# Operand sums of the second gate/up weight pair moved from GpSimd to VectorE in the opening group of the fast matrix product

A Trainium2 kernel in raw Bass, reviewed for correctness before it was run.

## The reference

~~~python
import math
import jax, jax.numpy as jnp
from jax import lax
import numpy as np
D_MODEL = 1024
BATCH = 1
SEQ = 1024
DEPTH = 1
DEC_BATCH = 8
DEC_SEQ = 8
PAST_LEN = 2048
PAGE_SIZE = 128
N_HEADS = 8
NOPE_DIM = 64
ROPE_DIM = 32
V_HEAD = 64
Q_LORA = 384
KV_LORA = 256
ATTN_WIDTH = N_HEADS * V_HEAD
CONV_CH = 512
CONV_K = 31
IN_WIDTH = Q_LORA + KV_LORA + ROPE_DIM + 2 * CONV_CH
MIX_WIDTH = ATTN_WIDTH + CONV_CH
D_FF = ((8 * D_MODEL // 3 + 255) // 256) * 256
PLE_DIM = 256
ROPE_THETA = 10000.0
Q_BLOCK = 128
EPS = 1e-6
NEG_INF = -1e30
SCALE = 1.0 / math.sqrt(NOPE_DIM + ROPE_DIM)
kernel_name = "hymba_conformer_mla_decoder_step"
F32 = jnp.float32
def rms_norm(x, g):
    xf = x.astype(F32)
    y = xf * lax.rsqrt(jnp.mean(xf * xf, axis=-1, keepdims=True) + EPS)
    return (y * g.astype(F32)).astype(x.dtype)
def layer_norm(x, g, b):
    xf = x.astype(F32)
    mu = jnp.mean(xf, axis=-1, keepdims=True)
    var = jnp.mean(jnp.square(xf - mu), axis=-1, keepdims=True)
    y = (xf - mu) * lax.rsqrt(var + EPS) * g.astype(F32) + b.astype(F32)
    return y.astype(x.dtype)
def rope_tables(pos):
    inv = 1.0 / (ROPE_THETA ** (jnp.arange(0, ROPE_DIM, 2, dtype=F32) / ROPE_DIM))
    ang = pos.astype(F32)[:, None] * inv[None, :]
    return jnp.cos(ang), jnp.sin(ang)
def apply_rope(x, cos, sin):
    x1, x2 = jnp.split(x.astype(F32), 2, axis=-1)
    return jnp.concatenate([x1 * cos - x2 * sin, x2 * cos + x1 * sin], axis=-1).astype(x.dtype)
def mixer_inputs(h, pos, lp):
    z = h @ lp["w_in"]
    c_q, c_kv, k_pe, u = jnp.split(z, [Q_LORA, Q_LORA + KV_LORA, Q_LORA + KV_LORA + ROPE_DIM], axis=-1)
    c_q = rms_norm(c_q, lp["q_lora_norm"])
    q = (c_q @ lp["w_uq"]).reshape(*c_q.shape[:-1], N_HEADS, NOPE_DIM + ROPE_DIM)
    cos, sin = rope_tables(pos)
    q_nope = rms_norm(q[..., :NOPE_DIM], lp["q_nope_norm"])
    q_pe = apply_rope(rms_norm(q[..., NOPE_DIM:], lp["q_pe_norm"]), cos[:, None], sin[:, None])
    c_kv = rms_norm(c_kv, lp["kv_norm"])
    k_pe = apply_rope(rms_norm(k_pe, lp["k_pe_norm"]), cos, sin)
    return q_nope, q_pe, c_kv, k_pe, u
def expand_kv(c_kv, lp):
    k_nope = (c_kv @ lp["w_uk"]).reshape(*c_kv.shape[:-1], N_HEADS, NOPE_DIM)
    k_nope = rms_norm(k_nope, lp["k_nope_norm"])
    v = (c_kv @ lp["w_uv"]).reshape(*c_kv.shape[:-1], N_HEADS, V_HEAD)
    return k_nope, v
def attn_scores(q_nope, q_pe, k_nope, k_pe):
    s = jnp.einsum("bqhd,bkhd->bhqk", q_nope, k_nope).astype(F32)
    s = s + jnp.einsum("bqhr,bkr->bhqk", q_pe, k_pe).astype(F32)
    return s * SCALE
def attend_prompt(q_nope, q_pe, c_kv, k_pe, lp):
    B, T = q_nope.shape[:2]
    k_nope, v = expand_kv(c_kv, lp)
    kpos = jnp.arange(T)
    def block(i):
        s0 = i * Q_BLOCK
        qn = lax.dynamic_slice_in_dim(q_nope, s0, Q_BLOCK, axis=1)
        qp = lax.dynamic_slice_in_dim(q_pe, s0, Q_BLOCK, axis=1)
        sc = attn_scores(qn, qp, k_nope, k_pe)
        qpos = s0 + jnp.arange(Q_BLOCK)
        sc = jnp.where(kpos[None, :] <= qpos[:, None], sc, NEG_INF)
        p = jax.nn.softmax(sc, axis=-1)
        return jnp.einsum("bhqk,bkhd->bqhd", p.astype(v.dtype), v)
    o = lax.map(block, jnp.arange(T // Q_BLOCK))
    return jnp.moveaxis(o, 0, 1).reshape(B, T, ATTN_WIDTH)
def online_update(carry, sc, v):
    m, l, acc = carry
    m_new = jnp.maximum(m, jnp.max(sc, axis=-1))
    alpha = jnp.exp(m - m_new)
    p = jnp.exp(sc - m_new[..., None])
    l = l * alpha + jnp.sum(p, axis=-1)
    acc = acc * alpha[..., None] + jnp.einsum("bhqk,bkhd->bhqd", p, v.astype(F32))
    return (m_new, l, acc)
def attend_sample(q_nope, q_pe, c_kv, k_pe, cache_ckv, cache_kpe, page_table, layer, lp):
    Bd, Tq = q_nope.shape[:2]
    init = (jnp.full((Bd, N_HEADS, Tq), NEG_INF, F32),
            jnp.zeros((Bd, N_HEADS, Tq), F32),
            jnp.zeros((Bd, N_HEADS, Tq, V_HEAD), F32))
    def page_step(carry, pages):
        ckv = cache_ckv[layer, pages]
        kpe = cache_kpe[layer, pages]
        k_nope, v = expand_kv(ckv.astype(q_nope.dtype), lp)
        sc = attn_scores(q_nope, q_pe, k_nope, kpe.astype(q_pe.dtype))
        return online_update(carry, sc, v), None
    carry, _ = lax.scan(page_step, init, page_table.T)
    k_nope, v = expand_kv(c_kv, lp)
    sc = attn_scores(q_nope, q_pe, k_nope, k_pe)
    idx = jnp.arange(Tq)
    sc = jnp.where(idx[None, :] <= idx[:, None], sc, NEG_INF)
    m, l, acc = online_update(carry, sc, v)
    o = (acc / l[..., None]).astype(q_nope.dtype)
    return jnp.transpose(o, (0, 2, 1, 3)).reshape(Bd, Tq, ATTN_WIDTH)
def conv_mixer(u, conv_state, lp):
    a, g = jnp.split(u, 2, axis=-1)
    glu = a * jax.nn.sigmoid(g)
    xc = jnp.concatenate([conv_state.astype(glu.dtype), glu], axis=1)
    y = lax.conv_general_dilated(xc, lp["conv_w"][:, None, :].astype(glu.dtype), (1,), "VALID",
                                 dimension_numbers=("NWC", "WIO", "NWC"),
                                 feature_group_count=CONV_CH) + lp["conv_b"]
    y = jax.nn.silu(layer_norm(y, lp["conv_ln_g"], lp["conv_ln_b"]))
    return y, xc[:, -(CONV_K - 1):]
def layer_forward(x, pe, pos, conv_state, attend, lp):
    h = rms_norm(x, lp["norm_mix"])
    q_nope, q_pe, c_kv, k_pe, u = mixer_inputs(h, pos, lp)
    attn = attend(q_nope, q_pe, c_kv, k_pe)
    conv, new_conv = conv_mixer(u, conv_state, lp)
    mix = jnp.concatenate([rms_norm(attn, lp["norm_out_attn"]), rms_norm(conv, lp["norm_out_conv"])], axis=-1)
    x = x + mix @ lp["w_out"]
    h = rms_norm(x, lp["norm_ffn"])
    x = x + (jax.nn.silu(h @ lp["w_gate"]) * (h @ lp["w_up"])) @ lp["w_down"]
    x = x + jax.nn.sigmoid(rms_norm(x, lp["norm_ple"]) @ lp["w_ple_gate"]) * (pe @ lp["w_ple_proj"])
    return x, c_kv, k_pe, new_conv
def setup_inputs(seed: int = 0) -> dict:
    key = jax.random.key(seed)
    ks = iter(jax.random.split(key, 48))
    def nrm(shape, scale=1.0):
        return jax.random.normal(next(ks), shape, F32) * scale
    def gain(n):
        return 1.0 + nrm((DEPTH, n), 0.05)
    n_pages = PAST_LEN // PAGE_SIZE
    n_used = DEC_BATCH * n_pages
    n_pool = n_used + n_used // 4
    page_table = jax.random.permutation(next(ks), n_pool)[:n_used].reshape(DEC_BATCH, n_pages).astype(jnp.int32)
    return {
        "x_prompt": nrm((BATCH, SEQ, D_MODEL)),
        "x_sample": nrm((DEC_BATCH, DEC_SEQ, D_MODEL)),
        "cache_ckv": nrm((DEPTH, n_pool, PAGE_SIZE, KV_LORA)),
        "cache_kpe": nrm((DEPTH, n_pool, PAGE_SIZE, ROPE_DIM)),
        "state_conv": nrm((DEPTH, DEC_BATCH, CONV_K - 1, CONV_CH), 0.5),
        "page_table": page_table,
        "p_prompt": nrm((DEPTH, BATCH, SEQ, PLE_DIM)),
        "p_sample": nrm((DEPTH, DEC_BATCH, DEC_SEQ, PLE_DIM)),
        "norm_mix": gain(D_MODEL),
        "w_in": nrm((DEPTH, D_MODEL, IN_WIDTH), D_MODEL ** -0.5),
        "q_lora_norm": gain(Q_LORA),
        "w_uq": nrm((DEPTH, Q_LORA, N_HEADS * (NOPE_DIM + ROPE_DIM)), Q_LORA ** -0.5),
        "kv_norm": gain(KV_LORA),
        "w_uk": nrm((DEPTH, KV_LORA, N_HEADS * NOPE_DIM), KV_LORA ** -0.5),
        "w_uv": nrm((DEPTH, KV_LORA, N_HEADS * V_HEAD), KV_LORA ** -0.5),
        "q_nope_norm": gain(NOPE_DIM),
        "k_nope_norm": gain(NOPE_DIM),
        "q_pe_norm": gain(ROPE_DIM),
        "k_pe_norm": gain(ROPE_DIM),
        "conv_w": nrm((DEPTH, CONV_K, CONV_CH), CONV_K ** -0.5),
        "conv_b": nrm((DEPTH, CONV_CH), 0.02),
        "conv_ln_g": gain(CONV_CH),
        "conv_ln_b": nrm((DEPTH, CONV_CH), 0.02),
        "norm_out_attn": gain(ATTN_WIDTH),
        "norm_out_conv": gain(CONV_CH),
        "w_out": nrm((DEPTH, MIX_WIDTH, D_MODEL), MIX_WIDTH ** -0.5),
        "norm_ffn": gain(D_MODEL),
        "w_gate": nrm((DEPTH, D_MODEL, D_FF), D_MODEL ** -0.5),
        "w_up": nrm((DEPTH, D_MODEL, D_FF), D_MODEL ** -0.5),
        "w_down": nrm((DEPTH, D_FF, D_MODEL), D_FF ** -0.5),
        "norm_ple": gain(D_MODEL),
        "w_ple_gate": nrm((DEPTH, D_MODEL, D_MODEL), D_MODEL ** -0.5),
        "w_ple_proj": nrm((DEPTH, PLE_DIM, D_MODEL), PLE_DIM ** -0.5),
    }
def reference(x_prompt, x_sample, cache_ckv, cache_kpe, state_conv, page_table, p_prompt, p_sample,
              norm_mix, w_in, q_lora_norm, w_uq, kv_norm, w_uk, w_uv, q_nope_norm, k_nope_norm,
              q_pe_norm, k_pe_norm, conv_w, conv_b, conv_ln_g, conv_ln_b, norm_out_attn, norm_out_conv,
              w_out, norm_ffn, w_gate, w_up, w_down, norm_ple, w_ple_gate, w_ple_proj):
    B, T = x_prompt.shape[:2]
    Bd, Tq = x_sample.shape[:2]
    pos_prompt = jnp.arange(T)
    pos_sample = PAST_LEN + jnp.arange(Tq)
    zero_conv = jnp.zeros((B, CONV_K - 1, CONV_CH), x_prompt.dtype)
    xp, xs = x_prompt, x_sample
    ckv_p, kpe_p, conv_p, ckv_s, kpe_s, conv_s = [], [], [], [], [], []
    for i in range(DEPTH):
        lp = {
            "norm_mix": norm_mix[i], "w_in": w_in[i], "q_lora_norm": q_lora_norm[i], "w_uq": w_uq[i],
            "kv_norm": kv_norm[i], "w_uk": w_uk[i], "w_uv": w_uv[i], "q_nope_norm": q_nope_norm[i],
            "k_nope_norm": k_nope_norm[i], "q_pe_norm": q_pe_norm[i], "k_pe_norm": k_pe_norm[i],
            "conv_w": conv_w[i], "conv_b": conv_b[i], "conv_ln_g": conv_ln_g[i], "conv_ln_b": conv_ln_b[i],
            "norm_out_attn": norm_out_attn[i], "norm_out_conv": norm_out_conv[i], "w_out": w_out[i],
            "norm_ffn": norm_ffn[i], "w_gate": w_gate[i], "w_up": w_up[i], "w_down": w_down[i],
            "norm_ple": norm_ple[i], "w_ple_gate": w_ple_gate[i], "w_ple_proj": w_ple_proj[i],
        }
        att_p = lambda qn, qp, ckv, kpe, lp=lp: attend_prompt(qn, qp, ckv, kpe, lp)
        att_s = lambda qn, qp, ckv, kpe, lp=lp, i=i: attend_sample(qn, qp, ckv, kpe, cache_ckv, cache_kpe,
                                                                   page_table, i, lp)
        xp, c1, k1, v1 = layer_forward(xp, p_prompt[i], pos_prompt, zero_conv, att_p, lp)
        xs, c2, k2, v2 = layer_forward(xs, p_sample[i], pos_sample, state_conv[i], att_s, lp)
        ckv_p.append(c1); kpe_p.append(k1); conv_p.append(v1)
        ckv_s.append(c2); kpe_s.append(k2); conv_s.append(v2)
    return (xp, xs, jnp.stack(ckv_p), jnp.stack(kpe_p), jnp.stack(conv_p),
            jnp.stack(ckv_s), jnp.stack(kpe_s), jnp.stack(conv_s))
_drawn_inputs = setup_inputs
def setup_inputs(seed=0):
    import zlib
    import numpy as np
    out = dict(_drawn_inputs(seed))
    spreads = {}
    factors = {'q_pe_norm': 6.385,
     'conv_ln_b': 5.203,
     'norm_ple': 8.0,
     'q_nope_norm': 4.556,
     'k_nope_norm': 3.422}
    for name, (base, spread) in spreads.items():
        noise = np.random.default_rng([zlib.crc32(name.encode()), seed]).standard_normal(out[name].shape)
        drawn = base * np.exp(spread * noise) if base else spread * noise
        out[name] = __import__('jax').numpy.asarray(drawn.astype(out[name].dtype))
    for name, factor in factors.items():
        out[name] = (out[name] * factor).astype(out[name].dtype)
    return out
~~~

## The kernel before

This version passed the check below.

Parts that the change does not touch are left out, as marked.

~~~python
from contextlib import ExitStack, contextmanager
import numpy as np
import concourse.bass as bass
from concourse import mybir
P = 128
DM = 1024
SEQ = 1024
NSEQ, TQ = 8, 8
NS = NSEQ * TQ
PAST, PAGE = 2048, 128
NPAGE = PAST // PAGE
NH, DN, DR, DV = 8, 64, 32, 64
DQ = DN + DR
QL, KL = 384, 256
CC, CK = 512, 31
HIST = CK - 1
INW = QL + KL + DR + 2 * CC
DFF = 2816
PLE = 256
EPS = 1e-6
SCALE = 1.0 / float(np.sqrt(np.float32(DN + DR)))
NEG = -1e30
TILES = SEQ // P
NT = TILES + 1
NTOK = SEQ + NS
KC = DM // P
LC = KL // P
CCH = CC // P
HALF = 512
GROUPS = DFF // (2 * P)
KT = DFF // P // 2
DN_PRODUCTS = ["P1", "P6", "P7", "P5", "P4", "P3", "P2"]
DN_SAMPLE = {"P1": 0, "P2": 0, "P3": 1}
DN_STEPS = [step for p in DN_PRODUCTS for k in range(KT) for step in
            [(p, k)] + ([("B12", k)] if p == "P3" and k in (0, 2, 4, 6, 8) else []) + ([("B12", k + 1)] if p == "P3" and k == KT - 2 else [])]
DN_LEFT = {"P1": 0, "P2": 1, "P4": 2, "P5": 3, "P6": 4, "P7": 5, "P3": 6}
DN_RIGHT = {"P5": 0, "P7": 1, "P4": 2, "P6": 3}
DN_PLAIN = {"P1": (0, 0), "B12": (0, 1), "P2": (1, 0), "P3": (1, 1)}
DN_BANKS = {p: ((6, 7, 2, 5), (3, 4, 1, 0))[i % 2] for i, p in enumerate(DN_PRODUCTS)}
DN_S_BANK = {"P1": 0, "P3": 6, "P2": 3}
DN_ADDS = {"P1": [(0, 0), (0, 1), (1, 0), (1, 1)], "P6": [(0, 1), (1, 0), (1, 1)], "P7": [(1, 0), (1, 1)], "P5": [(0, 1), (1, 1)],
           "P4": [(1, 0)], "P3": [(0, 1)], "P2": [(0, 0)]}
DN_TILES = [(p, t) for p in DN_PRODUCTS for t in (["s"] if p in DN_SAMPLE else []) + list(range(4))]
DN_EVAC = {tile: i + 1 for i, tile in enumerate(DN_TILES)}
DN_DONE = {tile: i + 1 for i, tile in enumerate(tile for tile in DN_TILES if tile[1] != 3)}
DN_RING, DN_LEAD = 6, 3
STEPS = TILES * NH // 2
SPLITS = [(0, -1), (0, 1), (1, -1), (1, 1), (0, 0), (1, 0)]
SPLIT_FOR = {(1, 0): 2, (0, 0): 5, (1, 1): 4, (0, 1): 6}
PART_PAGES = (0, 4, 8)
STAT_PAGES = ((0, 4), (4, 8), (8, 12), (12, 14), (14, 16))
NSTAT = len(STAT_PAGES)
FIRST_TAP_PAGES = (0, 1, 2, 4, 5, 6, 8, 9, 10, 12, 13, 14)
TAP_PAGES = (4, 6, 8, 9, 9, 9, 10, 13, 14)
PART_LOADS = (4 * 16, (4 + NPAGE) * 16, 8 * 16)
HT = 64
NHT = NTOK // HT
PAIRS = DFF // P
TH = NTOK // 2
TC = TH // 2
KH = KC // 2
GATE_LOADS = 64
SUM_PARTS = {"a": (0, 224), "b": (224, 352), "c": (352, 480), "d": (480, TH)}
PARTS = {"A": (0, TC), "B": (TC, TH)}
PRODUCTS = ["P1", "P2", "P6", "P5", "P7", "P3", "P4"]
NP = len(PRODUCTS)
LEFT = {"P1": "A11", "P6": "S2", "P2": "A12", "P5": "S1", "P7": "S3", "P3": "S4", "P4": "A22"}
RIGHT = {"P1": "B11", "P6": "T2", "P2": "B21", "P5": "T1", "P7": "T3", "P3": "B22", "P4": "T4"}
PRODUCT_BANK = {"P1": 0, "P2": 2, "P6": 4, "P5": 6, "P7": 0, "P3": 2, "P4": 4}
FIRST_PRODUCTS = [(0, "P1"), (0, "P2"), (1, "P1"), (1, "P2"), (0, "P3"), (0, "P6"), (0, "P5"), (0, "P7"), (0, "P4"),
                  (1, "P6"), (1, "P5"), (1, "P7"), (1, "P3"), (1, "P4")]
FIRST_LEFT = [(0, "A11"), (0, "A12"), (0, "S2"), (1, "A11"), (1, "A12"), (0, "S4"), (0, "S1"), (0, "S3"), (0, "A22"),
              (1, "S2"), (1, "S1"), (1, "S3"), (1, "S4"), (1, "A22")]
FIRST_RESULTS = [(0, "C11"), (1, "C11"), (0, "U2"), (0, "V5"), (0, "C22"), (0, "U3"), (0, "C12"), (0, "C21"),
                 (1, "U2"), (1, "V5"), (1, "C22"), (1, "U3"), (1, "C12"), (1, "C21")]
RESULTS = ["C11", "U2", "V5", "C22", "U3", "C12", "C21"]
FIRST_SUMS = [(0, "S3"), (0, "S1"), (0, "S2"), (0, "S4"), (1, "S3"), (1, "S1"), (1, "S2"), (1, "S4")]
HIGH_B = ["B11A", "B11B", "B21A", "B21B", "B22A", "T1A", "T2A", "B22B", "T2B", "T1B", "T3A", "T3B", "T4A", "T4B"]
B_DVE = ["low B11A", "low B11B", "low B21A", "T1a", "T2a", "T3a", "T4a", "low B21B", "T1b", "T2b", "T3b",
         "T1c", "T2c", "T3c", "low T1A", "low B22A", "T1d", "T2d", "T3d", "low B22B", "T4b", "low T2A", "T4c", "T4d", "low T2B",
         "low T1B", "low T3A", "low T3B", "low T4A", "low T4B"]
LATW = QL + KL + DR
LAT = QL // P + LC
ZCOLS = ((0, QL), (QL, KL + DR))
GBLOCKS = [(0, 256), (256, 384), (640, 448)]
GTILES = [2, 5, NT]
UNITS = [(0, 0), (1, 0), (0, 1), (1, 1), (0, 2), (1, 2), (2, 0), (2, 1), (2, 2), (3, 0), (3, 1), (3, 2)]
NU = len(UNITS)
YQ = NSEQ // 4
QC = NH // 2 * TQ
CW = NH // 2 * DN + 2 * QC
WO_ORDER = [0, 1, 6, 7, 2, 3, 4, 5]
W_ORDER = ["gw0g", "gw0a", "gw1", "wl0", "wl1", "wl2", "wl3", "gw2", "gw3", "wq", "wk", "wv", "cw"] + [f"cq{b}" for b in range(NSEQ)] + [f"wo{k}" for k in WO_ORDER]
CHUNK_AFTER = [1, 4, 6]
SEQ_TILES = [TILES] + list(range(TILES))
OUT_TILES = [7, 6, 0, 1, 2, 3, 4, 5, TILES]
PLE_TILES = [2, 3, 4, 5, 0, 1, 6, TILES, 7]
WO_PAGE = dict(zip(WO_ORDER, (3, 4, 8, 10, 11, 13, 14)))
# ... lines 99 to 101 left out
ALU = mybir.AluOpType
ACT = mybir.ActivationFunctionType
AXX = mybir.AxisListType.X
COLS = {}
# ... lines 106 to 108 left out
NCOL = sum(k for _, k in COLS.values())
# ... lines 110 to 124 left out
def build(nc, A, O):
    ctx = ExitStack()
    with ctx:
        ctx.enter_context(nc.allow_non_contiguous_dma("weights by slices, gains broadcast"))
        def sb(name, shape, dt=F32):
            return ctx.enter_context(nc.sbuf_tensor(name, shape, dt))
        def sem(name):
            return ctx.enter_context(nc.semaphore(name))
# ... lines 133 to 137 left out
        def late(name, at, n, dt):
            with ExitStack() as places:
                if at:
                    places.enter_context(nc.sbuf_tensor(name + "_before", [P, at], F32))
                w = places.enter_context(nc.sbuf_tensor(name, [P, n], dt))
# ... lines 143 to 158 left out
        with nc.sbuf_tensor("prob_s", [P, 2, 512], F32) as prob_s:
# ... lines 160 to 173 left out
        with nc.sbuf_tensor("wo_hi7", [P, DM], F32R) as wo_hi7:
            pass
        w_uk = sb("w_uk", [P, LC, NH * DN])
        with nc.sbuf_tensor("wo_hi6", [P, DM], F32R) as wo_hi6:
# ... lines 178 to 180 left out
        with nc.sbuf_tensor("arena", [P, arena_cols], F32) as arena:
            pass
        def window(name, at, shape, dt):
            n = int(np.prod(shape))
            with ExitStack() as places:
                if at:
                    places.enter_context(nc.sbuf_tensor(name + "_before", [P, at], F32))
                w = places.enter_context(nc.sbuf_tensor(name, [P, n], dt))
# ... lines 189 to 218 left out
        R = Region(0)
# ... lines 220 to 223 left out
        R = Region(0)
# ... lines 225 to 227 left out
        R = Region(lo_at)
# ... lines 229 to 231 left out
        R = Region(scr_at)
# ... lines 233 to 240 left out
        R = Region(scr_at)
        tap_rows = R.take(CC)[0:CK, :]
        gain_rows = R.take(P)[0:NCOL, :]
        R = Region(y0_at)
# ... lines 245 to 250 left out
        R = Region(shared_end)
# ... lines 252 to 275 left out
        EPS_AT = 183
        R = Region(ring_at)
# ... lines 278 to 283 left out
        R = Region(shared_end)
        mix_tok = R.take(NT, 2 * CC)
        attn_tok, conv_tok = mix_tok[:, :, 0:CC], mix_tok[:, :, CC:2 * CC]
        V = conv_tok
# ... lines 288 to 293 left out
        R = Region(b_keep_end - 2 * CC)
# ... lines 295 to 298 left out
        R = Region(b_keep_end)
# ... lines 300 to 303 left out
        R = Region(0)
# ... lines 305 to 310 left out
        R = Region(b_keep_end)
# ... lines 312 to 339 left out
        R = Region(lo_at + TILES * NH * P)
# ... lines 341 to 345 left out
        R = Region(s_self_end)
        k_hi = [[R.take_split(f"k_hi1{hp}", SEQ) for hp in range(2)]]
        q_hi = [[[Region(spare[2 * hp + a]).take_split(f"q_hi1{hp}{a}", 512) for a in range(2)] for hp in range(2)]]
        R = Region(cw_end)
# ... lines 350 to 353 left out
        R = Region(0)
        x2 = R.take(NT, DM)
        assert R.at <= s_low_end
        R = Region(NT * DM)
# ... lines 358 to 362 left out
        R = Region(w_out_end)
# ... lines 364 to 375 left out
        F = {}
# ... lines 377 to 379 left out
        R = Region(h_end)
# ... lines 381 to 384 left out
        R = Region(cw_end)
# ... lines 386 to 390 left out
        R = Region(kpe_end - NPAGE * DR)
        conv_n = R.take(CC)
        ln_b = R.take(CC)
        R = Region(cw_end - CC)
# ... lines 395 to 432 left out
        act_mid = nc.dram_tensor("act_mid", (KT, 7, P, HALF), F32).ap()
        act_s_mid = nc.dram_tensor("act_s_mid", (KT, 2, P, NS), F32).ap()
        wt_mid = nc.dram_tensor("wt_mid", (KT, 4, P, HALF), F32).ap()
        x_mid = nc.dram_tensor("x_mid", (P, 4, DM), F32).ap()
        SLOT = [OUT_TILES.index(t) for t in range(NT)]
        R = Region(s_low_end)
# ... lines 439 to 447 left out
        R = Region(b_keep_end + 3 * N2)
        sg = R.take(DM)
        R = Region(h_end)
        y_out = [R.take(DM), R.take(DM)]
        R = Region(act_at)
# ... lines 453 to 456 left out
        ps = ctx.enter_context(nc.psum_tensor("ps", [P, 8, 512], F32))
        S = {}
# ... lines 459 to 512 left out
        KPE_AT = CW - QC
# ... lines 514 to 522 left out
        def nt_dve_mean(dve, stage, n, rows, col):
            dve.wait_ge(s_(stage + "_sumsq"), n)
            nc.vector.tensor_scalar(st(col + 1)[0:rows], st(col)[0:rows], 1.0 / DM, EPS, ALU.mult,
                                    ALU.add).then_inc(s_(stage + "_ms"), 1)
        def nt_dve_scale(dve, stage, n, src, rows, col, out):
            dve.wait_ge(s_(stage + "_rstd"), n)
# ... lines 529 to 548 left out
        OUT = (2, 6)
# ... lines 550 to 553 left out
        def FIRST_C(n, name):
            return 1 + FIRST_RESULTS.index((n, name))
        def FIRST_A(n, name):
            return 1 + FIRST_LEFT.index((n, name))
        def bank_pair(b):
# ... lines 559 to 562 left out
            at, r = i * P, rows_of(OUT_TILES[i])
            cut = min(max(TH - at, 0), r)
            return [(th, at + r0 - th * TH, r0, r1) for th, r0, r1 in ((0, 0, cut), (1, cut, r)) if r1 > r0]
        def b_cols(v, part):
            at, end = PARTS[part] if part in PARTS else SUM_PARTS[part]
            return v[:, :, at:end]
        def b_sum(engine, name):
            what, part = name[0:2], name[2:]
            out, a, b = {"T1": ("B11", "B12", "B11"), "T2": (None, "B22", "B11"), "T3": ("B12", "B22", "B12"), "T4": ("B21", "B21", None)}[what]
            view = lambda f: b_cols(T2_full if f is None else F[f][0], part)
            return engine.tensor_tensor(view(out), view(a), view(b), ALU.subtract)
        def b_low(engine, name):
            what, part = name[0:-1], name[-1]
            return engine.tensor_tensor(b_cols(B_lo[what], part), b_cols(B_full[what], part), b_cols(B_hi[what][0], part), ALU.subtract)
        def a_low(name, s):
            return nc.vector.tensor_tensor(A_lo[name], A_from[s][name], A_hi[name][0], ALU.subtract)
        def a_high(name, s):
            return nc.scalar.activation(A_hi[name][1], A_from[s][name], ACT.Copy)
        def dn_step_done(i):
            return NP * PAIRS + i + 1
        def dn_first(p):
            return DN_STEPS.index((p, 0))
        def dn_last(p):
            return DN_STEPS.index((p, KT - 1))
        SLOT_PAGES = [PART_LOADS[i % 3] * (NSEQ // 2) + (16 if i % 3 == 2 else 0) for i in range(DN_RING)]
        PP_BANK = [4] + [2] * (NT - 1)
        X_BANK = [0, 4, 0, 6] + [0] * (NT - 4)
        CONST_BANK, GOUT_BANK, CT_BANK, QT_BANK, Q_BANK, K_BANK, V_BANK, KT_BANK = 6, 6, 6, 0, 2, 4, 5, 6
        Z_BANK = [4 - 2 * (t % 2) for t in range(TILES)] + [0]
        GLU_BANK = [2 + 2 * (j % 3) for j in range(NU)]
        block = ctx.enter_context(nc.Block())
        @block.sync
        def _(sp):
            def load_x(t):
                dst = x_in[t % 4] if t < TILES else x_in[t % 4][0:NS, :]
                sp.dma_start(dst, xp_v[t] if t < TILES else xs_v).then_inc(s_(f"x_loaded{t % 4}"), 16)
            def load_gw(c, s):
# ... lines 600 to 730 left out
            load_gu(0, 1)
            sp.wait_ge(s_("a_split"), FIRST_A(0, "A22"))
            load_gu(1, 0)
            sp.wait_ge(s_("a_split"), FIRST_A(1, "A22"))
            load_gu(1, 1)
            store_act(0, 0)
# ... lines 737 to 818 left out
        def _(pool):
# ... lines 820 to 844 left out
            def stat_x(t):
                r = rows_of(t)
                pool.wait_ge(s_("row_sumsq"), t + 1)
                ch.link(nc.gpsimd.tensor_scalar(st(9 + t)[0:r], st(t)[0:r], 1.0 / DM, EPS, ALU.mult, ALU.add))
                power(st(18 + t)[0:r], st(9 + t)[0:r], 1).then_inc(s_("row_rstd"), 1)
            def mean_eps(ms, sums, inv):
                ch.link(nc.gpsimd.tensor_tensor(ms, sums, inv, ALU.mult))
                ch.link(nc.gpsimd.tensor_scalar(ms, ms, EPS, None, ALU.add))
            def stat_z(i):
                r = rows_of(SEQ_TILES[i])
# ... lines 855 to 857 left out
            def stat_qk(i):
                r = rows_of(SEQ_TILES[i])
                pool.wait_ge(s_("qk_sums"), 2 * i + 1)
                ch.link(nc.gpsimd.tensor_tensor(st(132, 16)[0:r], st(108, 16)[0:r], eps_n[0:r, 0:16], ALU.add))
                power(st(156, 16)[0:r], st(132, 16)[0:r], 16).then_inc(s_("rstd_qk"), 1)
                pool.wait_ge(s_("qk_sums"), 2 * i + 2)
                ch.link(nc.gpsimd.tensor_tensor(st(148, 8)[0:r], st(124, 8)[0:r], eps_n[0:r, 16:24], ALU.add))
                power(st(172, 8)[0:r], st(148, 8)[0:r], 8).then_inc(s_("rstd_qk"), 1)
            def k_rope(i):
# ... lines 867 to 891 left out
            for i in range(1, NT):
                stat_z(i)
                if 4 <= i <= 6:
                    pool.wait_ge(s_("w_high"), W_HIGH("wq"))
                    k = i - 4
                    low = nc.gpsimd.tensor_tensor(wq_lo_r[:, k, :], wq_raw[:, k, :], wq_hi[:, k, :], ALU.subtract)
                    if i == 6:
                        low.then_inc(s_("w_low_pool"), 1)
                if i < NT - 2:
                    taps_sample(i - 1)
# ... lines 902 to 942 left out
            def low_q(b):
                pool.wait_ge(s_("w_high"), W_HIGH(f"cq{b}"))
                nc.gpsimd.tensor_tensor(cq(cw_lo_r, b), q_of(b), cq(cw_hi, b), ALU.subtract).then_inc(s_("w_low_pool"), 1)
            pool.wait_ge(s_("w_high"), W_HIGH("cw"))
            nc.gpsimd.tensor_tensor(cw_lo_r[:, :, :, QC:CW - QC], w_uk[:, :, :].rearrange("p k (a n) -> p k a n", a=2), cw_hi[:, :, :, QC:CW - QC], ALU.subtract)
            low_q(0)
            low_q(1)
            pool.wait_ge(s_("o_evac"), NH)
            set_page(1)
            nc.gpsimd.memset(q_bd, 0.0).then_inc(s_("self_place"), 1)
            nc.gpsimd.tensor_tensor(ident2, ident[:, 0:NS], ident[:, NS:2 * NS], ALU.add).then_inc(s_("self_place"), 1)
            def ln_pool(n, rows):
                pool.wait_ge(s_("var_ready"), n)
                nc.gpsimd.tensor_tensor(st(6)[0:rows], st(7)[0:rows], mhalf[0:rows, 0:1], ALU.pow).then_inc(s_("rstd_ln"), 1)
            def mix_pool(n, rows):
                pool.wait_ge(s_("msm_ready"), n)
                nc.gpsimd.tensor_tensor(st(22, 2)[0:rows], st(20, 2)[0:rows], mhalf[0:rows, 0:2], ALU.pow).then_inc(s_("rstd_m"), 1)
            def weight_sum(name, s):
                r = A_raw[s]
                out, a, b, op = {"S3": (s3t, r["A11"], r["A21"], ALU.subtract), "S1": (r["A21"], r["A21"], r["A22"], ALU.add),
                                 "S2": (s2t, r["A21"], r["A11"], ALU.subtract), "S4": (r["A12"], r["A12"], s2t, ALU.subtract)}[name]
                nc.gpsimd.tensor_tensor(out, a, b, op).then_inc(s_("s_sums"), 1)
            def weight_sums(n, loads, s, before):
                pool.wait_ge(s_(f"gate_loaded{s}"), GATE_LOADS + loads)
                if before is not None:
                    pool.wait_ge(s_("a_split"), before)
                weight_sum("S3", s)
                weight_sum("S1", s)
                pool.wait_ge(s_("s_sums"), 4 * n + 2)
                weight_sum("S2", s)
            def last_sum(n, s, ready):
                pool.wait_ge(s_("s_sums"), 4 * n + 3)
                pool.wait_ge(s_("a_split"), ready)
                weight_sum("S4", s)
            for b in range(NSEQ):
                for q, (g0, g1) in enumerate(STAT_PAGES):
                    pool.wait_ge(s_("msk_ready"), NSTAT * b + q + 1)
                    nc.gpsimd.tensor_tensor(rstd_k[:, g0:g1, :], ms_k[:, g0:g1, :],
                                            mhalf[:, 0:(g1 - g0) * NH].rearrange("p (g h) -> p g h", h=NH), ALU.pow).then_inc(s_("rstdk_ready"), 1)
                    if q == 0 and 1 <= b < NSEQ - 1:
                        low_q(b + 1)
                    if b == NSEQ - 1 and q == 0:
                        ln_pool(1, P)
                    if b == NSEQ - 1 and q == 1:
                        mix_pool(1, P)
            ln_pool(2, P)
            mix_pool(2, P)
            for j in range(1, NT):
                if j + 1 < NT:
                    ln_pool(j + 2, rows_of(OUT_TILES[j + 1]))
                    mix_pool(j + 2, rows_of(OUT_TILES[j + 1]))
                if j == NT - 1:
                    pool.wait_ge(s_("m_xn"), NT)
                    pool.wait_ge(s_("c_wout_done"), NT - 1)
                    weight_sums(0, 32, 0, None)
                nt_pool(pool, "c", j, P, 0)
            last_sum(0, 0, FIRST_A(0, "A12"))
            nt_pool(pool, "c", NT, NS, 0)
            pool.wait_ge(s_("b_dve"), 1 + B_DVE.index("low T3B"))
            weight_sums(1, 32, 1, FIRST_A(0, "S3"))
            last_sum(1, 1, FIRST_A(1, "A12"))
            with pool.Fori(1, GROUPS) as g:
                for s in range(2):
                    weight_sums(2 * g + s, 32 * g + 32, s, 2 * NP * g + (NP * (s - 1) + 1 + PRODUCTS.index("P7")))
                    last_sum(2 * g + s, s, 2 * NP * g + (NP * s + 1 + PRODUCTS.index("P2")))
            def low_pg(i, k):
                nc.gpsimd.tensor_tensor(w_pg_lo_r[i][:, k, :], w_pg[i][:, k, :], w_pg_hi[i][:, k, :], ALU.subtract).then_inc(s_("w_low_pool"), 1)
            def low_pp(k):
                nc.gpsimd.tensor_tensor(w_pp_lo_r[:, k, :], w_pp[:, k, :], w_pp_hi[:, k, :], ALU.subtract).then_inc(s_("w_low_pool"), 1)
            pool.wait_ge(s_("w_high"), len(W_ORDER) + 3)
            for k in range(KC // 2):
                low_pg(0, k)
            for k in range(PLE // P):
                low_pp(k)
            pool.wait_ge(s_("w_high"), len(W_ORDER) + 5)
            for k in range(KC // 2):
                low_pg(1, k)
            for j, t in enumerate(PLE_TILES):
                nt_pool(pool, "c", NT + j + 1, rows_of(t), 0)
        @block.scalar
        def _(act):
# ... lines 1024 to 1384 left out
            for j in range(1, NT):
# ... lines 1386 to 1408 left out
                if j == NT - 1:
                    act.wait_ge(s_("gate_loaded0"), GATE_LOADS + 32)
                    act.wait_ge(s_("c_wout_half"), 1)
                    high_a("A11", 0)
                    high_a("A12", 0)
                    act.wait_ge(s_("s_sums"), 3)
                    high_a("S2", 0)
            def copy_p1(s, bank):
# ... lines 1417 to 1425 left out
            x2_square(NT - 1)
            act.wait_ge(s_("gate_loaded1"), GATE_LOADS + 32)
            act.wait_ge(s_("prod_done"), FIRST(0, "P1"))
            high_a("A11", 1)
            copy_p1(0, 0)
            act.wait_ge(s_("b_dve"), 1 + B_DVE.index("T1b"))
            high_b("T1A")
            act.wait_ge(s_("c_rstd"), NT)
            nc.scalar.activation(xn2[0:NS, :], x2[0:NS, TILES, :], ACT.Copy, scale=st(2)[0:NS]).then_inc(s_("c_xn"), 1)
            act.wait_ge(s_("b_dve"), 1 + B_DVE.index("T2b"))
            high_b("T2A")
            act.wait_ge(s_("prod_done"), FIRST(0, "P2"))
            high_a("A12", 1)
            act.wait_ge(s_("s_sums"), 1 + FIRST_SUMS.index((0, "S4")))
            high_a("S4", 0)
            act.wait_ge(s_("prod_done"), FIRST(1, "P1"))
# ... lines 1442 to 1445 left out
            high_a("S1", 0)
            act.wait_ge(s_("b_dve"), 1 + B_DVE.index("T2d"))
            high_b("T2B")
            high_b("T1B")
            high_a("S3", 0)
            act.wait_ge(s_("b_dve"), 1 + B_DVE.index("T3d"))
            high_b("T3A")
            high_b("T3B")
# ... lines 1454 to 1456 left out
            act.wait_ge(s_("c_xT"), NT)
            act.wait_ge(s_("b_dve"), 1 + B_DVE.index("T4d"))
            high_b("T4A")
            high_b("T4B")
            act.wait_ge(s_("prod_done"), FIRST(0, "P6"))
            act.wait_ge(s_("s_sums"), 1 + FIRST_SUMS.index((1, "S2")))
            high_a("S2", 1)
            act.wait_ge(s_("c_done"), FIRST_C(1, "C11"))
# ... lines 1465 to 1470 left out
            silu_12()
            act.wait_ge(s_("s_sums"), 1 + FIRST_SUMS.index((1, "S4")))
            high_a("S4", 1)
            act.wait_ge(s_("prod_done"), FIRST(0, "P4"))
            high_a("A22", 1)
            act.wait_ge(s_("gate_loaded0"), GATE_LOADS + 64)
            high_a("A11", 0)
            high_a("A12", 0)
            act.wait_ge(s_("prod_done"), FIRST(1, "P6"))
            act.wait_ge(s_("s_sums"), 4 * 2 + 3)
            high_a("S2", 0)
            act.wait_ge(s_("prod_done"), FIRST(1, "P5"))
# ... lines 1483 to 1485 left out
            act.wait_ge(s_("prod_done"), FIRST(1, "P3"))
            act.wait_ge(s_("s_sums"), 4 * 2 + 4)
            high_a("S4", 0)
            act.wait_ge(s_("c_done"), FIRST_C(1, "C12"))
# ... lines 1490 to 1492 left out
            def pair_act(g, s, last):
# ... lines 1494 to 1498 left out
                if not last:
                    act.wait_ge(s_(f"gate_loaded{1 - s}"), 32 * g + (GATE_LOADS + 32 + 32 * s))
                    high_a("A11", 1 - s)
                    done(g, s, "P2")
# ... lines 1503 to 1505 left out
                if not last:
                    done(g, s, "P6")
                    act.wait_ge(s_("s_sums"), 8 * g + (4 * s + 4 + 3))
                    high_a("S2", 1 - s)
                    done(g, s, "P5")
# ... lines 1511 to 1513 left out
                    done(g, s, "P3")
                    act.wait_ge(s_("s_sums"), 8 * g + (4 * s + 4 + 4))
                    high_a("S4", 1 - s)
                else:
# ... lines 1518 to 1570 left out
        def _(dve):
# ... lines 1572 to 1614 left out
            def sum_sample(i):
# ... lines 1616 to 1618 left out
                ch.link(nc.vector.reduce_sum(out, prod, AXX))
                nc.vector.tensor_scalar(out, out, gcol[:, c + COLS["conv_b"][0]:c + COLS["conv_b"][0] + 1], None, ALU.add).then_inc(s_("ys_summed"), 1)
            dve.wait_ge(s_("g_mix_loaded"), 17)
            ch.link(nc.vector.tensor_copy(g_mix, ps[:, 2:4, :].rearrange("p a n -> p (a n)")))
# ... lines 1623 to 1790 left out
            nc.vector.tensor_tensor(s_self[0:NS, :, :, :].rearrange("p h b q -> p h (b q)"),
                                    ps[0:NS, 2, :].rearrange("p (h n) -> p h n", h=NH),
                                    self_mask[:, :].unsqueeze(1).to_broadcast([NS, NH, NS]), ALU.add).then_inc(s_("self_ready"), 1)
            dve.wait_ge(s_("self_ready"), 1)
            def row_max(g, k):
                dve.wait_ge(s_("scores_done"), seq_of(g, k) + 1)
                if g == 0:
# ... lines 1798 to 1801 left out
                    nc.vector.tensor_tensor_reduce(out=row, in0=row, in1=short_mask[:, 4 * P - cols:4 * P], scale=-1.0, scalar=3e38,
                                                   op0=ALU.add, op1=ALU.min, accum_out=nmax_of(g, k)).then_inc(s_("nmax_ready"), 1)
                    return
                nc.vector.tensor_reduce(nmax_of(g, k), s_view(g, k)[:, 0:(unit_of(g, k)[2] + 1) * P], AXX, ALU.max, negate=True)\
# ... lines 1806 to 1877 left out
            def quad(b, s, q):
# ... lines 1879 to 1882 left out
                nc.vector.tensor_tensor(s_tok[s][:, 4 * q:4 * q + 4, :], s_part.rearrange("p g h q -> p g (h q)"),
                                        ps[:, PE_BANK, 0:4 * NS].rearrange("p (g n) -> p g n", n=NS), ALU.add).then_inc(s_("sc_used"), 1)
            def last_quad(b, s):
                quad(b, s, 3)
# ... lines 1887 to 1912 left out
            def variance(i):
                r = slice(0, rows_of(OUT_TILES[i]))
                dve.wait_ge(s_("var_sumsq"), i + 1)
                nc.vector.tensor_scalar(st(7)[r], st(24)[r], 1.0 / CC, EPS, ALU.mult, ALU.add).then_inc(s_("var_ready"), 1)
            def layer_norm(i):
                r = slice(0, rows_of(OUT_TILES[i]))
# ... lines 1919 to 1921 left out
                ch.link(nc.vector.scalar_tensor_tensor(conv_n[r, :], conv_n[r, :], st(6)[r], ln_g[r, :], ALU.mult, ALU.mult))
                nc.vector.tensor_tensor(conv_n[r, :], conv_n[r, :], ln_b[r, :], ALU.add).then_inc(s_("ln_ready"), 1)
            def mix_stat(i):
                r = slice(0, rows_of(OUT_TILES[i]))
                dve.wait_ge(s_("mix_sumsq"), i + 1)
                nc.vector.tensor_scalar(st(20, 2)[r], st(16, 2)[r], 1.0 / CC, EPS, ALU.mult, ALU.add).then_inc(s_("msm_ready"), 1)
            def mix_scale(i):
                t, r = OUT_TILES[i], slice(0, rows_of(OUT_TILES[i]))
# ... lines 1930 to 1967 left out
            def sum_b(name):
                b_sum(nc.vector, name).then_inc(s_("b_dve"), 1)
            def low_b(name):
                dve.wait_ge(s_("b_high"), 1 + HIGH_B.index(name))
                b_low(nc.vector, name).then_inc(s_("b_dve"), 1)
            def summed(name):
                dve.wait_ge(s_("b_dve"), 1 + B_DVE.index(name))
            def seq_dve(b, s, prev):
                for g in range(NPAGE):
# ... lines 1977 to 1987 left out
                    for g0, g1 in STAT_PAGES:
                        if g == g1 - 1:
                            dve.wait_ge(s_("ksum_done"), NPAGE * b + g + 1)
                            nc.vector.tensor_scalar(ms_k[:, g0:g1, :], ms_k[:, g0:g1, :], 1.0, DN * EPS,
                                                    ALU.mult, ALU.add).then_inc(s_("msk_ready"), 1)
                    if g in (7, 11):
                        quad(b, s, q - 1)
# ... lines 1995 to 2073 left out
            sum_b("T1b")
            first_low(0, "A11")
            first_low(0, "A12")
            residual(NT - 1)
            summed("T1b")
            sum_b("T2b")
            sum_b("T3b")
            nt_dve_mean(dve, "c", NT, NS, 0)
            first_low(0, "S2")
            first_low(1, "A11")
            dve.wait_ge(s_("c_hT"), NT - 1)
            sum_b("T1c")
# ... lines 2086 to 2088 left out
            low_b("T1A")
            first_low(1, "A12")
            first_low(0, "S4")
            summed("T3c")
            low_b("B22A")
# ... lines 2094 to 2099 left out
            low_b("B22B")
            sum_b("T4b")
            summed("T4b")
            low_b("T2A")
            sum_b("T4c")
            sum_b("T4d")
            summed("T4d")
            low_b("T2B")
            def result(out, bank, add):
                nc.vector.tensor_tensor(two(out), bank_pair(bank), two(add), ALU.add).then_inc(s_("c_done"), 1)
            def times_22(n, s):
                dve.wait_ge(s_("silu_done"), n)
                nc.vector.tensor_tensor(act_v[s][:, TH:NTOK], act_v[s][:, TH:NTOK], V5, ALU.mult)
            def times_21(n, s):
                dve.wait_ge(s_("c_done"), n)
                nc.vector.tensor_tensor(act_v[s][:, 0:TH], act_v[s][:, 0:TH], U2[s], ALU.mult).then_inc(s_("act_ready"), 1)
            def known(n, name):
                dve.wait_ge(s_("c_done"), FIRST_C(n, name))
            def first_done(n, name):
                dve.wait_ge(s_("prod_done"), FIRST(n, name))
            first_done(0, "P2")
            dve.wait_ge(s_("p1_copied"), 1)
            result(act_v[0][:, 0:TH], 6, U2[0])
            first_low(0, "S1")
            low_b("T1B")
            first_done(1, "P2")
            dve.wait_ge(s_("p1_copied"), 2)
            result(act_v[1][:, 0:TH], 0, U2[1])
            first_done(0, "P6")
            result(U2[0], 4, U2[0])
            first_low(0, "S3")
            low_b("T3A")
            low_b("T3B")
            first_low(0, "A22")
            first_done(0, "P5")
            known(0, "U2")
            result(V5, 6, U2[0])
            low_b("T4A")
            low_b("T4B")
            first_done(0, "P7")
            known(0, "V5")
            result(act_v[0][:, TH:NTOK], 0, V5)
            result(U2[0], 0, U2[0])
            first_low(1, "S2")
            result(V5, 2, V5)
            first_low(1, "S1")
            first_low(1, "S3")
            first_done(0, "P4")
            known(0, "U3")
            result(U2[0], 4, U2[0])
            times_22(3, 0)
            times_21(FIRST_C(0, "C21"), 0)
            first_low(1, "S4")
            first_low(1, "A22")
            first_done(1, "P6")
            result(U2[1], 6, U2[1])
            low_a(2 * NP + 1, "A11", 0)
            low_a(2 * NP + 2, "A12", 0)
            low_a(2 * NP + 3, "S2", 0)
            first_done(1, "P5")
            known(1, "U2")
            result(V5, 2, U2[1])
            low_a(2 * NP + 4, "S1", 0)
            first_done(1, "P7")
            known(1, "V5")
            result(act_v[1][:, TH:NTOK], 0, V5)
            result(U2[1], 0, U2[1])
            low_a(2 * NP + 5, "S3", 0)
            first_done(1, "P3")
            result(V5, 6, V5)
            low_a(2 * NP + 6, "S4", 0)
            times_22(4, 1)
            first_done(1, "P4")
# ... lines 2173 to 2181 left out
            def act_sums(g):
                halves = [act_v[s][:, 0:SEQ].rearrange("p (a n) -> p a n", n=HALF) for s in range(2)]
                dve.wait_ge(s_("act_ready"), 2 * g + 2)
                dve.wait_ge(s_("mid_stored"), 32 * g + 16)
                nc.vector.tensor_tensor(act_sum[:, 0, :], halves[0][:, 1, :], halves[1][:, 1, :], ALU.add).then_inc(s_("sum_ready"), 1)
                nc.vector.tensor_tensor(act_sum[:, 2, :], halves[0][:, 0, :], halves[0][:, 1, :], ALU.subtract).then_inc(s_("sum_ready"), 1)
                dve.wait_ge(s_("sum_ready"), 8 * g + 1)
# ... lines 2189 to 2207 left out
            def pair_dve(g, s, last, early=False):
# ... lines 2209 to 2215 left out
                def made(name):
                    dve.wait_ge(s_("c_done"), 14 * g + (7 * s + 1 + RESULTS.index(name)))
                low_a(2 * NP * g + (NP * s + NP), "A22", s)
                low_next(1)
                if s == 0:
# ... lines 2221 to 2264 left out
            def last_act_sums():
                halves = [act_v[s][:, 0:SEQ].rearrange("p (a n) -> p a n", n=HALF) for s in range(2)]
                dve.wait_ge(s_("act_ready"), PAIRS)
                dve.wait_ge(s_("mid_stored"), 32 * KT - 16)
                nc.vector.tensor_tensor(act_sum[:, 0, :], halves[0][:, 1, :], halves[1][:, 1, :], ALU.add).then_inc(s_("sum_ready"), 1)
                nc.vector.tensor_tensor(act_sum[:, 2, :], halves[0][:, 0, :], halves[0][:, 1, :], ALU.subtract).then_inc(s_("sum_ready"), 1)
                dve.wait_ge(s_("sum_ready"), 8 * KT - 1)
# ... lines 2272 to 2275 left out
            def part_h4(j, b):
# ... lines 2277 to 2283 left out
                low = h4_hi_r[:, k, NS:P] if t == TILES else h4_lo_r[:, k, 0:n]
                nc.vector.tensor_tensor(low, h4_full[:, k, 0:n], h4_hi[:, k, 0:n], ALU.subtract).then_inc(s_("h4_split"), 1)
            def low_p(j):
                r = rows_of(PLE_TILES[j])
# ... lines 2288 to 2290 left out
            def gated(j, h, count):
# ... lines 2292 to 2294 left out
                ch.link(nc.vector.tensor_tensor(sg[r, w], sg[r, w], ps[r, 5 + h[0]:6 + h[-1], :].rearrange("p a n -> p (a n)"), ALU.mult))
                nc.vector.tensor_tensor(y_out[s][r, w], sg[r, w], x2[r, t, w], ALU.add).then_inc(s_("y_ready"), 1)
            def add_block(p, t, half, n):
                tile, w = OUT_TILES[4 * half + t], slice(n * HALF, (n + 1) * HALF)
                return nc.vector.tensor_tensor(x2[:, tile, w], x2[:, tile, w], ps[:, DN_BANKS[p][t], :], ALU.add)
            def add_sample(p):
                rows, w = slice(0, NS), slice(DN_SAMPLE[p] * HALF, (DN_SAMPLE[p] + 1) * HALF)
                dve.wait_ge(s_("dn_done"), DN_DONE[p, "s"])
                ch.link(nc.vector.tensor_tensor(x2[rows, TILES, w], x2[rows, TILES, w], ps[rows, DN_S_BANK[p], :], ALU.add))
                nc.vector.tensor_tensor(x2[rows, TILES, w], x2[rows, TILES, w], ps[NS:P, DN_S_BANK[p], :], ALU.add).then_inc(s_("dn_evac"), 1)
            def add_tile(p, t, part):
                if t < 3:
# ... lines 2307 to 2346 left out
            for j, t in enumerate(PLE_TILES):
# ... lines 2348 to 2352 left out
                if t == TILES:
                    dve.wait_ge(s_("pg_done"), j + 1)
                    dve.wait_ge(s_("y_ready"), j)
                    ch.link(nc.vector.tensor_copy(sg[0:NS, :], ps[NS:P, 3:5, :].rearrange("p a n -> p (a n)")))
                    nc.vector.tensor_tensor(sg[0:NS, :], sg[0:NS, :], ps[0:NS, 3:5, :].rearrange("p a n -> p (a n)"), ALU.add).then_inc(s_("s_done"), 1)
                if j + 1 < NT:
                    part_h4(j + 1, 0)
# ... lines 2360 to 2370 left out
        def _(pe):
# ... lines 2372 to 2396 left out
            def turn_side():
                pe.wait_ge(s_("consts"), 16 * (len(COLS) + 1))
                tr(ps[:, CONST_BANK, 0:NCOL], gain_rows, ident[0:NCOL, 0:NCOL])
                for c in range(CCH):
# ... lines 2401 to 2849 left out
            def first(n, name, bank):
                b = RIGHT[name]
                pe.wait_ge(s_("a_split"), FIRST_A(n, LEFT[name]))
                for c, part in enumerate("AB"):
                    low = "low " + b + part
                    pe.wait_ge(s_("b_dve"), 1 + B_DVE.index(low))
                    last = product_half(name, bank, c)
                last.then_inc(s_("prod_done"), 1)
# ... lines 2858 to 2966 left out
            for j, t in enumerate(PLE_TILES):
# ... lines 2968 to 2995 left out
                if j == 0:
                    pe.wait_ge(s_("w_low_pool"), 6 + NSEQ + KC // 2 + PLE // P)
                    pe.wait_ge(s_("dn_evac"), len(DN_TILES))
                else:
                    pe.wait_ge(s_("y_ready"), j)
# ... lines 3001 to 3009 left out
_INS = ["x_prompt", "x_sample", "cache_ckv", "cache_kpe", "state_conv", "page_table", "p_prompt", "p_sample",
# ... lines 3011 to 3013 left out
_OUTS = [(1, SEQ, DM), (NSEQ, TQ, DM), (1, 1, SEQ, KL), (1, 1, SEQ, DR), (1, 1, HIST, CC),
         (1, NSEQ, TQ, KL), (1, NSEQ, TQ, DR), (1, NSEQ, HIST, CC)]
def rope_rows():
    pos = np.concatenate([np.arange(SEQ), np.tile(PAST + np.arange(TQ), NSEQ)]).astype(np.float32)
# ... lines 3018 to 3020 left out
def kernel(**inputs):
# ... lines 3022 to 3027 left out
    for name in _INS:
        a = _np.ascontiguousarray(inputs[name])
        arrays[f"in_{name}"] = a
        args[name] = nc.dram_tensor(f"in_{name}", a.shape, _mybir.dt.from_np(a.dtype), kind="ExternalInput").ap()
    arrays["in_rope"] = rope_rows()
    args["rope"] = nc.dram_tensor("in_rope", arrays["in_rope"].shape, _mybir.dt.float32, kind="ExternalInput").ap()
    outs = [nc.dram_tensor(f"out_{i}", shape, _mybir.dt.float32, kind="ExternalOutput").ap() for i, shape in enumerate(_OUTS)]
# ... lines 3035 to 3038 left out
~~~

## The change

In the first group, the four weight sums S3, S1, S2 and S4 of the second pair are now computed on VectorE, placed between that engine's product results and its low-part subtractions. GpSimd keeps the sums of the first pair, then waits for all eight first-group sums before it enters its loop over the remaining groups. A shared helper `sum_of` names the operands, so both engines issue the same arithmetic and count on the same semaphore `s_sums`. The aim is to have these sums ready when ScalarE and VectorE split them, without a slower GpSimd pass beside a busy VectorE.

~~~diff
--- before.py
+++ after.py
@@ -577,8 +577,12 @@
         def a_low(name, s):
             return nc.vector.tensor_tensor(A_lo[name], A_from[s][name], A_hi[name][0], ALU.subtract)
         def a_high(name, s):
             return nc.scalar.activation(A_hi[name][1], A_from[s][name], ACT.Copy)
+        def sum_of(name, s):
+            r = A_raw[s]
+            return {"S3": (s3t, r["A11"], r["A21"], ALU.subtract), "S1": (r["A21"], r["A21"], r["A22"], ALU.add),
+                    "S2": (s2t, r["A21"], r["A11"], ALU.subtract), "S4": (r["A12"], r["A12"], s2t, ALU.subtract)}[name]
         def dn_step_done(i):
             return NP * PAIRS + i + 1
         def dn_first(p):
             return DN_STEPS.index((p, 0))
@@ -957,12 +961,9 @@
             def mix_pool(n, rows):
                 pool.wait_ge(s_("msm_ready"), n)
                 nc.gpsimd.tensor_tensor(st(22, 2)[0:rows], st(20, 2)[0:rows], mhalf[0:rows, 0:2], ALU.pow).then_inc(s_("rstd_m"), 1)
             def weight_sum(name, s):
-                r = A_raw[s]
-                out, a, b, op = {"S3": (s3t, r["A11"], r["A21"], ALU.subtract), "S1": (r["A21"], r["A21"], r["A22"], ALU.add),
-                                 "S2": (s2t, r["A21"], r["A11"], ALU.subtract), "S4": (r["A12"], r["A12"], s2t, ALU.subtract)}[name]
-                nc.gpsimd.tensor_tensor(out, a, b, op).then_inc(s_("s_sums"), 1)
+                nc.gpsimd.tensor_tensor(*sum_of(name, s)).then_inc(s_("s_sums"), 1)
             def weight_sums(n, loads, s, before):
                 pool.wait_ge(s_(f"gate_loaded{s}"), GATE_LOADS + loads)
                 if before is not None:
                     pool.wait_ge(s_("a_split"), before)
@@ -997,11 +998,9 @@
                     weight_sums(0, 32, 0, None)
                 nt_pool(pool, "c", j, P, 0)
             last_sum(0, 0, FIRST_A(0, "A12"))
             nt_pool(pool, "c", NT, NS, 0)
-            pool.wait_ge(s_("b_dve"), 1 + B_DVE.index("low T3B"))
-            weight_sums(1, 32, 1, FIRST_A(0, "S3"))
-            last_sum(1, 1, FIRST_A(1, "A12"))
+            pool.wait_ge(s_("s_sums"), len(FIRST_SUMS))
             with pool.Fori(1, GROUPS) as g:
                 for s in range(2):
                     weight_sums(2 * g + s, 32 * g + 32, s, 2 * NP * g + (NP * (s - 1) + 1 + PRODUCTS.index("P7")))
                     last_sum(2 * g + s, s, 2 * NP * g + (NP * s + 1 + PRODUCTS.index("P2")))
@@ -2114,8 +2113,10 @@
                 dve.wait_ge(s_("c_done"), n)
                 nc.vector.tensor_tensor(act_v[s][:, 0:TH], act_v[s][:, 0:TH], U2[s], ALU.mult).then_inc(s_("act_ready"), 1)
             def known(n, name):
                 dve.wait_ge(s_("c_done"), FIRST_C(n, name))
+            def sum_a(name):
+                nc.vector.tensor_tensor(*sum_of(name, 1)).then_inc(s_("s_sums"), 1)
             def first_done(n, name):
                 dve.wait_ge(s_("prod_done"), FIRST(n, name))
             first_done(0, "P2")
             dve.wait_ge(s_("p1_copied"), 1)
@@ -2135,15 +2136,23 @@
             known(0, "U2")
             result(V5, 6, U2[0])
             low_b("T4A")
             low_b("T4B")
+            dve.wait_ge(s_("s_sums"), 1 + FIRST_SUMS.index((0, "S4")))
+            dve.wait_ge(s_("gate_loaded1"), GATE_LOADS + 32)
+            sum_a("S3")
+            sum_a("S1")
+            dve.wait_ge(s_("s_sums"), 1 + FIRST_SUMS.index((1, "S1")))
+            sum_a("S2")
             first_done(0, "P7")
             known(0, "V5")
             result(act_v[0][:, TH:NTOK], 0, V5)
             result(U2[0], 0, U2[0])
             first_low(1, "S2")
             result(V5, 2, V5)
             first_low(1, "S1")
+            dve.wait_ge(s_("s_sums"), 1 + FIRST_SUMS.index((1, "S2")))
+            sum_a("S4")
             first_low(1, "S3")
             first_done(0, "P4")
             known(0, "U3")
             result(U2[0], 4, U2[0])
~~~

## The check

The check is the build for the chip, then a run in the instruction-level simulator with its race detector on. The run must end, and the outputs must be finite and agree with the reference within bounds. The ways it can end:

A. it passes
B. a data race: two accesses to the same memory (SBUF, PSUM or DRAM) that nothing orders, a PSUM bank conflict among them
C. a semaphore race: a wait that different increments can meet, or an increment or clear that is not ordered with a wait and can change what the wait sees
D. deadlock or hang: instructions wait on each other for ever, whether the build finds the cycle, the simulator stops, or the run times out
E. NaN or inf turns up in an output or on the way
F. wrong values: finite, but they differ from the reference by more than the check allows
G. a read of memory that was never written or still holds another tile's data, or an access out of bounds
H. the build refuses the kernel: no space, an operand or instruction that the hardware rules do not allow, or a check of the builder such as low-precision accumulation
I. the chip stops the program with an error

## The review, before the run

**Counts on `s_sums`.** `FIRST_SUMS` has eight entries, four per pair.
- GpSimd raises 1 to 4. VectorE first waits for `(0, "S4")`, which is 4, then raises 5 (S3) and 6 (S1). It waits for 6, raises 7 (S2), later waits for 7 and raises 8 (S4).
- GpSimd resumes after `pool.wait_ge(s_("s_sums"), len(FIRST_SUMS))`, which is 8, so its next increment is 9. The loop's waits for 10 and 11 (`4 * n + 2`, `4 * n + 3` with n = 2) still fit.
- The two incrementing engines hand over through a wait each time, so no value can be reached by a different mix. ScalarE's waits for 3, 4, 7, 8 and 11 keep their meaning.

**`s3t`.** The dropped wait was `a_split >= FIRST_A(0, "S3")`. On VectorE, `first_low(0, "S3")` precedes `sum_a("S3")` in program order. That low part reads `A_hi`, so it has to follow ScalarE's `high_a("S3", 0)`. Both old readers are therefore done. The old writer on GpSimd is covered by the wait for 4. The loop's next write waits for 8 and for `a_split` 14 − 7 + 5 = 12, which is `FIRST_A(1, "S3")`.

**`s2t`.** Its old readers are ScalarE, `first_low(0, "S2")` and GpSimd's S4 of pair 0. The wait for 4 covers the last. The new S4 reads `s2t` after the wait for 7. GpSimd overwrites it only after 8 and 10.

**`A_raw[1]`.**
- `gate_loaded1 >= 96` is waited for.
- S1 writes A21 in place right after S3 reads it. This is a write after a read on one in-order engine. The passing version already has that pattern on VectorE: `result(act_v[0][:, TH:NTOK], 0, V5)` is followed by `result(V5, 2, V5)` with no wait on the first. GpSimd also ran S3 then S1 this way.
- S2 reads the new A21 after the wait for 6.
- S4 overwrites A12. `first_low(1, "A12")` is much earlier on VectorE and follows ScalarE's high part, and `first_done(1, "P2")`, whose product waits for `a_split` 5, which `FIRST_A(1, "A12")` gives, replaces the dropped `a_split` wait.
- The reload `load_gu(1, 1)` waits for `FIRST_A(1, "A22")` = 14, which VectorE raises after all four sums.

**Reads of the new sums by VectorE.** `first_low(1, "S2")` follows ScalarE's high part, which waits for 7. `first_low(1, "S4")` follows one that waits for 8. S1 and S3 are covered by 7. No same-engine read relies on issue order alone, which the Trainium skill's VectorE page says is unsafe.

**Deadlock, the place that deserves the least trust.** ScalarE now gets count 7 only after VectorE has passed `first_done(0, "P5")` and `low_b("T4B")`.
- ScalarE issues `high_b("T4A")` and `high_b("T4B")` before it waits for 7, and the pair-0 high parts also come earlier.
- Product (0, "P5") needs the S1 split of pair 0 and T1's low parts, and these do not depend on ScalarE's later work.
- S4 sits after `first_low(1, "S1")` and before `first_low(1, "S3")`. ScalarE makes S1 and S3 high before it waits for 8, so neither engine waits on the other in a circle.
- The wait for 4 was already implied by `first_low(0, "S4")`.
- GpSimd has nothing left to deliver before its loop.

**Dropped `b_dve` wait on GpSimd.** It asked for "low T3B". VectorE's sums come after T4B, so nothing starts earlier than before.

**Operands and numerics.** `tensor_tensor(out, a, b, op)` has the same argument order on both engines, as `b_sum` shows. `a_low` already reads these same views on VectorE. The operations stay fp32 add and subtract with the same operand order. No PSUM bank is touched, and `c_done`, `b_dve` and `a_split` receive no extra increments.

**Residual risk.** Some of ScalarE's waits and the body of `first_low` are not shown, and `sum_of` could shadow a hidden name.

Chances: A 90%, B 3%, C 2%, D 2%, E 0.5%, F 1%, G 0.5%, H 1%, I 0%.

Forecast: A

## The result

The version failed with a data race.

~~~text
RaceCondition: Single-core race (core 0)
WRITE(s3t) without proper synchronization with prior op READ(s3t) which is DVE instruction #1190, but this WRITE is only synchronized with DVE instructions through #1189.
Prior Instruction I-9296 : DVE TensorTensor wait:S[a_high]>=8 out=[dt.float32r@S3_lo_set:[[512, 128], [1, 512]]] in=[dt.float32@s3t_set:[[512, 128], [1, 512]], dt.float32@S3_hi_set:[[512, 128], [1, 512]]] op=AluOpType.subtract  update:S[a_split]++1
Current Instruction I-9312 : DVE TensorTensor wait:S[gate_loaded1]>=96 out=[dt.float32@s3t_set:[[512, 128], [1, 512]]] in=[dt.float32@w_raw1_set:[[2048, 128], [1, 512]], dt.float32@w_raw1_set+1024:[[2048, 128], [1, 512]]] op=AluOpType.subtract  update:S[s_sums]++1
~~~

## The repair

A later version passed the same check. Against the failing version:

~~~diff
--- before.py
+++ after.py
@@ -2133,18 +2133,19 @@
             low_b("T3B")
             first_low(0, "A22")
             first_done(0, "P5")
             known(0, "U2")
             result(V5, 6, U2[0])
             low_b("T4A")
             low_b("T4B")
             dve.wait_ge(s_("s_sums"), 1 + FIRST_SUMS.index((0, "S4")))
             dve.wait_ge(s_("gate_loaded1"), GATE_LOADS + 32)
+            dve.wait_ge(s_("a_split"), FIRST_A(0, "S3"))
             sum_a("S3")
             sum_a("S1")
             dve.wait_ge(s_("s_sums"), 1 + FIRST_SUMS.index((1, "S1")))
             sum_a("S2")
             first_done(0, "P7")
             known(0, "V5")
             result(act_v[0][:, TH:NTOK], 0, V5)
             result(U2[0], 0, U2[0])
             first_low(1, "S2")
~~~

## Why

The fault is a write after a read on one engine, with nothing that orders the write after the read's completion. VectorE runs `first_low(0, "S3")`, which reads `s3t` into the low part of pair 0. After six further VectorE instructions in the printed order, `sum_a("S3")` overwrites `s3t` with pair 1's sum. Program order is the only thing that puts the first before the second. For this pair the race detector asks for a semaphore wait that reaches the reader.

The message matches these two instructions. The prior one writes `S3_lo_set` from `s3t_set` and `S3_hi_set`, waits for `S[a_high]>=8` and raises `a_split`. `(0, "S3")` is at index 7 in `FIRST_LEFT`, so its count is 8. The current one writes `s3t_set` from two places in `w_raw1_set` and raises `s_sums`.

The phrase "only synchronized with DVE instructions through #1189" can be worked out from the waits that VectorE has passed by then:
- `first_done(0, "P5")` reaches TensorE, whose product needs the left operand S1, count 7 on `a_split`. That stops short of 8.
- `known(0, "U2")` waits for `c_done` 3, since `(0, "U2")` is third in `FIRST_RESULTS`. The instruction that raises it, `result(U2[0], 4, U2[0])`, stands directly before `first_low(0, "S3")`. That fits #1189 and #1190; the mapping is counted from the code, not printed by the tool.
- `s_sums` at 4 covers GpSimd's sums, and `gate_loaded1` at 96 covers the DMA load. Neither depends on the low part of S3.
- The waits on `b_high` inside `low_b` follow ScalarE's high parts. The message shows that they do not reach #1190.

The next VectorE wait that would reach the reader is the one for `s_sums` at 6, raised by `sum_a("S1")`, a later instruction of the same engine, if the detector counts as its word "through" suggests. `first_done(0, "P7")`, whose product uses the left operand S3, follows it. Both stand after `sum_a("S3")`, too late for the write.

Before the change the sum ran on GpSimd through `weight_sums(1, 32, 1, FIRST_A(0, "S3"))`. Its `before` argument became `pool.wait_ge(s_("a_split"), before)` with the value 8. The move to VectorE dropped that wait.

The repair is one line, `dve.wait_ge(s_("a_split"), FIRST_A(0, "S3"))`, ahead of `sum_a("S3")`. It waits for the very increment that the reader makes on completion. This cures the missing order rather than hiding it, and it restores the old condition. It cannot block for ever, since `first_low(0, "S3")` is issued earlier on the same engine. The version with the line passed.

The other waits dropped in the move did not need to return. The wait on "low T3B" is still absent. So is the explicit `a_split` wait before S4; its reader `first_low(1, "A12")` has count 5, below what VectorE has already synchronized with. The helper `sum_of` and the counts on `s_sums` have no part in the fault.

One point is not settled. `sum_a("S1")` overwrites A21, which `sum_a("S3")` has just read, with no wait between them, and the repaired version passes. That write is in place: S1 also reads A21. The write of `s3t` does not read its target. Whether this difference is what the detector goes by is not shown.

## On a chip

Nothing shown measures a write after a read on one engine. The Trainium skill's VectorE page reports stale data for a same-engine read after write without a semaphore, and says that one intervening VectorE instruction removes it. Here six VectorE instructions stand between the read and the write, so harm on a chip looks unlikely, but that is inferred and not run.

## The review in hindsight

The step that went wrong is in the paragraph on `s3t`: "`first_low(0, "S3")` precedes `sum_a("S3")` in program order", concluding "Both old readers are therefore done." That holds for ScalarE's read, which `a_high` orders. For VectorE's own read it takes issue order for completion. The review had noted that the `a_split` wait was dropped, and put no wait in its place.

For S1's write of A21 it gave a precedent, `result(act_v[0][:, TH:NTOK], 0, V5)` followed by `result(V5, 2, V5)`. That second write is in place and reads V5 itself, as S1 reads A21, and the repaired version, which leaves S1 as it was, passes. The write of `s3t` only overwrites, so the precedent does not carry over to it.

Two things in the code showed the need. Listing VectorE's waits before `sum_a("S3")` gives a reach that ends at `known(0, "U2")`, one instruction before the reader, with the waits for `s_sums` at 6 and on P7 still to come. And in the loop over `PLE_TILES`, VectorE waits on `y_ready`, which its own `gated` raises, before `tensor_copy` overwrites `sg`, which `gated` had read.

The checks of the `s_sums` counts, of deadlock and of operands stand; the repaired version keeps all of that and passes.

## What to carry to other kernels

When work moves to the engine that also reads the buffer, a wait that protected the buffer does not become redundant through program order alone. For each plain overwrite by a compute instruction, one that does not read its target, find the last reader even on the same engine, and name the wait or explicit drain that reaches that reader's completion. Compute how far the passed waits reach, since a reach that ends one instruction short can still be a race to the checker. A precedent that writes in place does not vouch for a plain overwrite.
